# A change to a kernel

A Trainium2 kernel in raw Bass. Each change is traced through the code before it is run; then its result is given, and at the end why.

## The inputs

From the reference program:

~~~python
D_MODEL = 1024
BATCH = 1
SEQ = 256
DEPTH = 2
GRID_W = 64
CTX_LEN = 256
N_MIXERS = 2
EPS = 1e-6
MLA_HEADS = 16
Q_LORA = 512
KV_LORA = 256
QK_NOPE = 64
QK_ROPE = 32
V_HEAD = 64
ROPE_THETA = 10000.0
Q_BLOCK = 128
SSD_EXPAND = 2
SSD_INNER = SSD_EXPAND * D_MODEL
SSD_HEADDIM = 64
SSD_HEADS = SSD_INNER // SSD_HEADDIM
SSD_GROUPS = 4
SSD_STATE = 128
SSD_CONV = 5
SSD_CONV_DIM = SSD_INNER + 2 * SSD_GROUPS * SSD_STATE
SSD_IN_DIM = SSD_INNER + SSD_CONV_DIM + 2 * SSD_HEADS
CHUNK = 128
FFN_HIDDEN = ((8 * D_MODEL // 3 + 255) // 256) * 256
kernel_name = "hybrid_mla_ssd_diffusion_block"
_drawn_inputs = setup_inputs
def setup_inputs(seed: int = 0) -> dict:
    key = jax.random.key(seed)
    ks = jax.random.split(key, 32)
    NA = (DEPTH + 1) // 2
    NB = DEPTH // 2
    f32 = jnp.float32
    nrm = lambda k, shape, s: jax.random.normal(k, shape, f32) * s
    gain = lambda k, shape: 1.0 + 0.02 * jax.random.normal(k, shape, f32)
    dt0 = jnp.exp(jax.random.uniform(ks[22], (NB, 2, SSD_HEADS), f32, math.log(1e-3), math.log(1e-1)))
    return {
        "x": nrm(ks[0], (BATCH, SEQ, D_MODEL), 1.0),
        "c": nrm(ks[1], (BATCH, D_MODEL), 1.0),
        "ctx": nrm(ks[2], (BATCH, CTX_LEN, D_MODEL), 1.0),
        "c_ctx": nrm(ks[3], (D_MODEL,), 1.0),
        "ada_w": nrm(ks[4], (DEPTH, D_MODEL, 6 * D_MODEL), D_MODEL ** -0.5),
        "ada_b": nrm(ks[5], (DEPTH, 6 * D_MODEL), 0.02),
        "norm_mix": gain(ks[6], (DEPTH, D_MODEL)),
        "norm_ffn": gain(ks[7], (DEPTH, D_MODEL)),
        "ffn_w1": nrm(ks[8], (DEPTH, D_MODEL, FFN_HIDDEN), D_MODEL ** -0.5),
        "ffn_w3": nrm(ks[9], (DEPTH, D_MODEL, FFN_HIDDEN), D_MODEL ** -0.5),
        "ffn_w2": nrm(ks[10], (DEPTH, FFN_HIDDEN, D_MODEL), FFN_HIDDEN ** -0.5),
        "mla_w_in": nrm(ks[11], (NA, D_MODEL, Q_LORA + KV_LORA + QK_ROPE), D_MODEL ** -0.5),
        "mla_q_norm": gain(ks[12], (NA, Q_LORA)),
        "mla_w_uq": nrm(ks[13], (NA, Q_LORA, MLA_HEADS * (QK_NOPE + QK_ROPE)), Q_LORA ** -0.5),
        "mla_kv_norm": gain(ks[14], (NA, KV_LORA)),
        "mla_w_ukv": nrm(ks[15], (NA, KV_LORA, MLA_HEADS * (QK_NOPE + V_HEAD)), KV_LORA ** -0.5),
        "mla_w_o": nrm(ks[16], (NA, MLA_HEADS * V_HEAD, D_MODEL), (MLA_HEADS * V_HEAD) ** -0.5),
        "ssd_w_in": nrm(ks[17], (NB, D_MODEL, SSD_IN_DIM), D_MODEL ** -0.5),
        "ssd_conv_w": nrm(ks[18], (NB, SSD_CONV, SSD_CONV_DIM), SSD_CONV ** -0.5),
        "ssd_conv_b": nrm(ks[19], (NB, SSD_CONV_DIM), 0.02),
        "ssd_dt_bias": dt0 + jnp.log(-jnp.expm1(-dt0)),
        "ssd_a_log": jnp.log(jax.random.uniform(ks[20], (NB, 2, SSD_HEADS), f32, 1.0, 16.0)),
        "ssd_d": gain(ks[21], (NB, SSD_HEADS)),
        "ssd_norm": gain(ks[23], (NB, SSD_INNER)),
        "ssd_w_o": nrm(ks[24], (NB, SSD_INNER, D_MODEL), SSD_INNER ** -0.5),
        "final_norm": gain(ks[25], (D_MODEL,)),
    }
def setup_inputs(seed=0):
    import zlib
    import numpy as np
    out = dict(_drawn_inputs(seed))
    spreads = {}
    factors = {'norm_mix': 4.543,
     'norm_ffn': 2.882,
     'mla_q_norm': 8.0,
     'mla_kv_norm': 8.0,
     'ssd_conv_b': 25.156,
     'ssd_d': 64.0,
     'ssd_norm': 36.174,
     'final_norm': 8.308}
    for name, (base, spread) in spreads.items():
        noise = np.random.default_rng([zlib.crc32(name.encode()), seed]).standard_normal(out[name].shape)
        drawn = base * np.exp(spread * noise) if base else spread * noise
        out[name] = __import__('jax').numpy.asarray(drawn.astype(out[name].dtype))
    for name, factor in factors.items():
        out[name] = (out[name] * factor).astype(out[name].dtype)
    return out
~~~

## The kernel

This version passes the check below. Parts that the changes do not touch are left out, as marked.

~~~python
import numpy as np
D = 1024
CTX = 256
LAT = 256
TOK = CTX + LAT
KD = D // 128
HEADS = 16
ROPE = 32
QKD = 96
KQ = 512 // 128
KKV = 256 // 128
HID = 2816
KH = HID // 128
SH = 32
GH = 8
GROUPS = 4
GW = GH * 64
INNER = 2048
KI = INNER // 128
EPS = 1e-6
GRID_W = 64
PAR = {}
_at = 0
for _name, _n in (("c", 8), ("cctx", 8), ("ada_b", 96), ("norm_mix", 16), ("norm_ffn", 16), ("q_norm", 4),
                  ("kv_norm", 2), ("conv_w", 120), ("conv_b", 24), ("ssd_norm", 16), ("final", 8)):
    PAR[_name] = _at
    _at += _n
NPAR = _at
TAB = {"ident": 0, "gt": 128, "lt": 256, "le": 384, "ge": 512, "swap": 640, "cos": 768, "sin": 1024}
NTAB = 1280
IN = 0
VB = IN + KD
HP = VB + 2
WO = HP + 16
F0 = WO + 8
G0 = F0 + 2 * KH
BC = G0 + 3 * KD
DT = BC + 8
XS = DT + 1
ZS = XS + 16
SO = ZS + 16
F1 = SO + 2 * KD
G1 = F1 + 2 * KH
NBLK = G1 + 3 * KD
ADA0 = 16
# ... lines 46 to 52 stand in the diff
X_BANK = (5, 6, 7, 0)
PT_BANK = (5, 6, 2)
def g0(m):
    return G0 + 3 * m
def block_cols():
    cols = [1024] * NBLK
    for n in range(IN, IN + KD):
        cols[n] = 896
    for n in range(HP, HP + 16):
        cols[n] = 512
    cols[DT] = 512
    return cols
COLS = block_cols()
# ... lines 66 to 72 stand in the diff
SPLIT = {3: (5, 6, 7), 4: (7,)}
NB = [sum(k for v, k in enumerate(NORM_K[:w]) if v not in SPLIT and v != 2) for w in range(len(NORM_K) + 1)]
DONE = [len([v for v in range(w) if v not in SPLIT]) for w in range(len(NORM_K) + 1)]
def pooled(w):
    return NORM_K[w] - len(SPLIT[w]) if w in SPLIT else NORM_K[w] - 1
USED = [len([v for v in range(w) if v not in (0, 5) and v not in SPLIT]) for w in range(len(NORM_K) + 1)]
SQ = [sum(pooled(v) if v in SPLIT else NORM_K[v] for v in range(w) if v not in (0, 5)) for w in range(len(NORM_K) + 1)]
SHARED = (0, 6)
ACC = [6, 6, 6, 6, 3, 6, 6, 6]
ODD = [sum(NORM_K[v] // 2 for v in range(w) if v in SHARED) for w in range(len(NORM_K) + 1)]
NORM_BANK = [6, 7, 6, 6, 6, 6, 6, 6]
SQ_AT = {(3, 5): 2, (3, 6): 3, (3, 7): 4, (4, 7): 2}
HALF = ((1, 0, CTX), (0, CTX, TOK))
ADD1, ADD2, ADD3, ADD4 = 11, 20, 28, 36
def z_bank(t):
    return 4 + t % 2 if t < 4 else 5
SO_ORDER = [(m, 0) for m in range(4)] + [(m, 1) for m in range(4)] + [(m, r) for m in range(4, 8) for r in range(2)]
C_BANK = (6, 7, 0, 1)
def conv_bank(t):
    return X_BANK[t % 4] if t >= 8 else C_BANK[t - 4] if t >= 4 else (0, 1, 4, 5)[t]
def conv_block(t):
    return BC + t if t < 8 else XS + t - 8
def conv_splits(t):
    first = ([BC + 4, BC + 5], [BC + 6, BC + 7], [DT], [XS], [XS + 1], [XS + 2], [XS + 3], [])
    return first[t] if t < 8 else [XS + t - 4]
SO_BANK = (0, 1, 2, 3, 5, 7, 4, 0)
STATE_TILES = (((0, 0), (1, 2), (2, 4)), ((0, 1), (1, 3), (3, 5)))
def late(t, k):
    return t >= k if isinstance(t, int) else True
def program(nc, a, out):
    import concourse.bass as bass
    from concourse import mybir
    from contextlib import ExitStack
    f32, f32r = mybir.dt.float32, mybir.dt.float32r
    ALU, ACT, AX = mybir.AluOpType, mybir.ActivationFunctionType, mybir.AxisListType
    MUL, ADD, SUB = ALU.mult, ALU.add, ALU.subtract
    ds = bass.ds
    with ExitStack() as fixed:
        def sb(name, shape, dt=f32, stack=fixed):
            return stack.enter_context(nc.sbuf_tensor(name, shape, dt))
        def sem(name):
            return fixed.enter_context(nc.semaphore(name))
# ... lines 115 to 138 left out
            cgh, cgl = (sb(f"c_gained_{p}", [128, KKV, TOK], f32r, ph) for p in ("hi", "lo"))
        with ExitStack() as ph:
            Hmh, Hml = (sb(f"mla_h_{p}", [128, KD, TOK], f32r, ph) for p in ("hi", "lo"))
            Oh, Ol = Hmh, Hml
            cq = sb("cq", [128, KKV, TOK], f32, ph)
            vec_mla = sb("vec_weights", [128, 2, 1024], f32, ph)
            prod_mla = sb("vec_products", [128, 1024], f32, ph)
            kf = sb("k_heads", [128, 4, TOK], f32, ph)
            cnh, cnl = (sb(f"c_normed_{p}", [128, KQ + KKV, TOK], f32r, ph) for p in ("hi", "lo"))
# ... lines 148 to 159 left out
            H0h, H0l = (sb(f"ffn0_h_{p}", [128, KD, TOK], f32r, ph) for p in ("hi", "lo"))
            U0h, U0l = (sb(f"ffn0_hidden_{p}", [128, KH, TOK], f32r, ph) for p in ("hi", "lo"))
# ... lines 162 to 167 left out
                H1h, H1l = (sb(f"ssd_h_{p}", [128, KD, TOK], f32r, ph2) for p in ("hi", "lo"))
# ... lines 169 to 177 left out
                Hyh, Hyl = (sb(f"y_{p}", [128, KI, LAT], f32r, ph2) for p in ("hi", "lo"))
# ... lines 179 to 204 left out
            H2h, H2l = (sb(f"ffn1_h_{p}", [128, KD, LAT + 2], f32r, ph) for p in ("hi", "lo"))
            U1h, U1l = (sb(f"ffn1_hidden_{p}", [128, KH, LAT], f32r, ph) for p in ("hi", "lo"))
# ... lines 207 to 209 left out
        w_hi, w_lo, w_used = sem("w_hi"), sem("w_lo"), sem("w_used")
# ... lines 211 to 252 left out
        def _(sp):
            def load(n, s, dst_cols, src):
                if late(n, RING):
                    sp.wait_ge(w_lo, n - RING + 1)
                sp.dma_start(raw[s % RING][:, 0:dst_cols], src).then_inc(raw_loaded[s % RING], 16)
            def one(name, t):
                return a[name][ds(t, 1), :, :].rearrange("o p n -> (o p) n")
            def vec(v, dst):
                if late(v, 2):
                    sp.wait_ge(vec_used, v - 1)
                sp.dma_start(dst, one("vec_w", v)).then_inc(vec_in[v % 2], 16)
            def ada_start(q):
                sp.dma_start(astart[:, 2 * q:2 * q + 2, :], a["ada_w"][2 * q:2 * q + 2, :, :].rearrange("o p n -> p o n")).then_inc(ada_first[q], 16)
            sp.dma_start(par[:, :], a["par"]).then_inc(par_in, 16)
            for i in range(2):
                sp.dma_start(X[:, 4 * i:4 * i + 4, :], a["xT"][:, 4 * i:4 * i + 4, :]).then_inc(x_in[i], 16)
            ada_start(0)
            sp.dma_start(tab[:, :], a["tab"]).then_inc(inputs_in, 16)
            ada_start(1)
            ada_start(2)
            ada_start(3)
            load(IN, IN, 896, one("w_in", 0))
            load(IN + 1, IN + 1, 896, one("w_in", 1))
            ada_start(4)
            ada_start(5)
            load(IN + 2, IN + 2, 896, one("w_in", 2))
            load(IN + 3, IN + 3, 896, one("w_in", 3))
            ada_start(6)
            ada_start(7)
            load(IN + 4, IN + 4, 896, one("w_in", 4))
            sp.dma_start(crow[:, :, :], a["crow"]).then_inc(crow_in, 16)
            vec(0, vec_mla[:, 0, :])
            vec(1, vec_mla[:, 1, :])
            for t in range(5, 8):
                load(IN + t, IN + t, 896, one("w_in", t))
            sp.dma_start(rows[:, :], a["rows"]).then_inc(inputs_in, 16)
            for t in range(2):
                load(VB + t, VB + t, 1024, one("w_uv", t))
            for t in range(2):
                vec(2 + t, vec_mla[:, t, :])
            for b in range(4):
                load(HP + b, HP + b, 512, one("w_heads", b))
            vec(4, vec_mla[:, 0, :])
            load(HP + 4, HP + 4, 512, one("w_heads", 4))
            vec(5, vec_mla[:, 1, :])
            for b in range(5, 8):
                load(HP + b, HP + b, 512, one("w_heads", b))
            at = VEC_HEADS
            for i in range(HEADS):
                b = i + 8
                if b < 16:
                    load(HP + b, HP + b, 512, one("w_heads", b))
                elif i - 8 < 4:
                    t = i - 8
                    load(WO + t, WO + t, 1024, one("w_o", t))
                if i in VEC_STEPS:
# ... lines 309 to 315 stand in the diff
                load(F0 + 2 * j, F0 + 2 * u, 1024, one("w1", j))
                load(F0 + 2 * j + 1, F0 + 2 * u + 1, 1024, one("w3", j))
            def two(j):
                for r in range(2):
                    sp.wait_ge(vec_used, VEC_FFN + 2 * j + r - 1)
                    sp.dma_start(vec_w[r], one("vec_w", VEC_FFN + 2 * j + r)).then_inc(vec_in[r], 16)
            both(0, 0)
            both(1, 1)
            sp.wait_ge(h_lo, 16)
            for u in range(2):
                both(2 + u, u)
                two(u)
            with sp.Fori(2, KH // 2) as i:
                for u in range(2):
                    both(2 * i + u, u)
                    two(2 * i + u - 2)
            K3 = ((0, 8), (8, 16), (16, KH))
            for m in range(8):
                for r, (k0, k1) in enumerate(K3):
                    load(g0(m) + r, g0(m) + r, 128 * (k1 - k0), one("w2", m)[:, 128 * k0:128 * k1])
                    if 3 * m + r in (1, 3, 6, 9, 12, 15, 18, 21):
                        two(KH - 2 + (1, 3, 6, 9, 12, 15, 18, 21).index(3 * m + r))
            for t in range(8):
                load(BC + t, BC + t, 1024, one("w_xbc", t))
            load(DT, DT, 512, a["w_dt"])
            with sp.Fori(0, 4) as i:
                for u in range(4):
                    load(XS + 4 * i + u, XS + u, 1024, one("w_xbc", 8 + 4 * i + u))
            with sp.Fori(0, 4) as i:
                for u in range(4):
                    load(ZS + 4 * i + u, ZS + u, 1024, one("w_z", 4 * i + u))
            with sp.Fori(0, 4) as i:
                for u in range(4):
                    load(SO + 4 * i + u, SO + u, 1024, one("w_so", 4 * i + u))
            with sp.Fori(0, KH // 2) as i:
                for u in range(2):
                    load(F1 + 4 * i + 2 * u, F1 + 2 * u, 1024, one("w1", KH + 2 * i + u))
                    load(F1 + 4 * i + 2 * u + 1, F1 + 2 * u + 1, 1024, one("w3", KH + 2 * i + u))
            with sp.Fori(0, 2) as i:
                for u in range(4):
                    for r, (k0, k1) in enumerate(K3):
                        load(G1 + 12 * i + 3 * u + r, G1 + 3 * u + r, 128 * (k1 - k0), one("w2", 8 + 4 * i + u)[:, 128 * k0:128 * k1])
            for k in range(KD):
                sp.wait_ge(out_done, k + 1)
# ... lines 360 to 362 left out
        def _(pool):
# ... lines 364 to 462 left out
            pool.wait_ge(w_used, ZS)
# ... lines 464 to 487 left out
        def _(act):
            A = nc.scalar.activation
            def hi(n, s):
                if isinstance(n, int) and n >= NBLK:
                    return
                act.wait_ge(raw_loaded[s % RING], 4 * (n - s % RING) + 16)
                if late(n, RING):
                    act.wait_ge(w_used, n - RING + 1)
                c = COLS[s]
                A(wh[s % RING][:, 0:c], raw[s % RING][:, 0:c], ACT.Copy).then_inc(w_hi, 1)
            def square(w, k, src):
                m = SQ[w] + k
                if k >= 2:
                    act.wait_ge(sq_used, m - 1 - USED[w])
                else:
                    act.wait_ge(sum_done, DONE[w])
                A(T[:, m % 2, 0:src.shape[-1]], src, ACT.Square).then_inc(sq_ready, 1)
            def squares(w, m, q0, c0):
                act.wait_ge(added, q0 + m + 1)
                square(w, m, X[:, m, c0:TOK])
            def rms(w, n, dim):
                act.wait_ge(sum_done, DONE[w] + 1)
                if w >= 1:
                    act.wait_ge(inv, DONE[w])
                A(T[:, 4, 0:n], bank[NORM_BANK[w]][:, 0:n], ACT.Sqrt, bias=eps[:, 0:1], scale=1.0 / dim).then_inc(root, 1)
            def sqrt_table(i):
                A(spare[:, i:i + 1], eps[:, 0:1], ACT.Sqrt)
            def square_half(w, i, m, h, count):
                act.wait_ge(added, count)
                _, c0, c1 = HALF[h]
                A(T[:, SQ_AT[w, m], c0:c1], X[:, m, c0:c1], ACT.Square).then_inc(h_sq, 1)
            def rms_half(w, h):
                _, c0, c1 = HALF[h]
                act.wait_ge(h_sum, 2 * (w - 3) + h + 1)
                A(T[:, 4, c0:c1], bank[6 + h][:, 0:256], ACT.Sqrt, bias=eps[:, 0:1], scale=1.0 / D).then_inc(h_root, 1)
            def his_half(w, h, ks, hdst, gn, shift):
                m, c0, c1 = HALF[h]
                b = 2 * (w - 3) + h
                for k in ks:
                    if k % 2 == 0:
                        act.wait_ge(h_nv, 4 * b + k // 2 + 1)
                        A(hdst[:, k, c0:c1], T[:, 2 + k // 2 % 2, c0:c1], ACT.Identity, bias=shift(k, m)).then_inc(h_hi, 1)
                    else:
                        act.wait_ge(h_nx, 4 * b + k // 2 + 1)
                        v = T[:, 6 + k // 2 % 2, c0:c1]
                        A(v, v, ACT.Identity, bias=shift(k, m), scale=gn(k, m)).then_inc(h_odd, 1)
                        act.wait_ge(h_odd, 4 * b + k // 2 + 1)
                        A(hdst[:, k, c0:c1], v, ACT.Copy).then_inc(h_hi, 1)
            def norm_halves(w, n, base, hdst, gn, shift):
                S = len(SPLIT[w])
                for i, m in enumerate(SPLIT[w]):
                    square_half(w, i, m, 0, base + i + 1)
                hi(n, n)
# ... lines 541 to 554 stand in the diff
                t0 = groups[0][1]
                for k in ks or range(NORM_K[w]):
                    act.wait_ge(nv, NB[w] + k + 1)
                    for g, (m, c0, c1) in enumerate(groups):
                        v = T[:, 2 + k % 2, c0 - t0:c1 - t0]
                        if shift is None:
                            ins = A(hdst(k, c0, c1), v, ACT.Copy)
                        else:
                            ins = A(hdst(k, c0, c1), v, ACT.Identity, bias=shift(k, m))
                    ins.then_inc(nhi, 1)
            def his_shared(w, groups, hdst, gn, shift):
                t0, t1 = groups[0][1], groups[-1][2]
                for k in range(NORM_K[w]):
                    if k % 2 == 0:
                        act.wait_ge(nv, NB[w] + k + 2)
                        for m, c0, c1 in groups:
                            v = T[:, 2 + k // 2 % 2, c0 - t0:c1 - t0]
                            if shift is None:
                                ins = A(hdst(k, c0, c1), v, ACT.Copy)
                            else:
                                ins = A(hdst(k, c0, c1), v, ACT.Identity, bias=shift(k, m))
                    else:
                        act.wait_ge(nx, ODD[w] + k // 2 + 1)
                        for m, c0, c1 in groups:
                            v = T[:, 6 + k // 2 % 2, c0 - t0:c1 - t0]
                            if shift is None:
                                ins = A(v, v, ACT.Copy, scale=gn(k, m))
                            else:
                                ins = A(v, v, ACT.Identity, bias=shift(k, m), scale=gn(k, m))
                        ins.then_inc(nodd, 1)
                        act.wait_ge(nodd, ODD[w] + k // 2 + 1)
                        ins = A(hdst(k, t0, t1), T[:, 6 + k // 2 % 2, 0:t1 - t0], ACT.Copy)
                    ins.then_inc(nhi, 1)
            act.wait_ge(par_in, 16)
            act.wait_ge(ones_set, 1)
            A(scm[:, :, 0:2].rearrange("p k s -> p s k"), par[:, 0:16].rearrange("p (s k) -> p s k", s=2), ACT.Silu).then_inc(silu_c, 1)
            act.wait_ge(ones_set, 3)
            sqrt_table(0)
            for k in range(KD):
                if k % 4 == 0:
                    act.wait_ge(x_in[k // 4], 16)
                A(T[:, k, :], X[:, k, :], ACT.Square).then_inc(x_sq, 1)
            rms(0, TOK, D)
# ... lines 598 to 762 left out
            for m in range(5):
                hi(WO + m + RING, WO + m + RING)
# ... lines 765 to 788 left out
            def z_out(t):
                act.wait_ge(w_used, ZS + t + 1)
                A(zs[:, t, :], bank[z_bank(t)][:, 0:LAT], ACT.Copy).then_inc(z_cp, 1)
                hi(ZS + t + 4, ZS + t + 4)
# ... lines 793 to 921 left out
            for m in range(8):
# ... lines 923 to 932 left out
                else:
                    hi(SO + 2 * m - 8, SO + 2 * m - 8)
                    hi(SO + 2 * m - 7, SO + 2 * m - 7)
# ... lines 936 to 942 left out
            for n in range(8, 12):
                hi(SO + n, SO + n)
# ... lines 945 to 952 left out
            for m in range(1, 8):
                if m in (1, 2, 4, 5):
                    n = SO + 12 + (1, 2, 4, 5).index(m)
                    hi(n, n)
                if m == 6:
                    hi(SO + 16, SO + 16)
                    hi(SO + 17, SO + 17)
                if m == 7:
                    hi(SO + 18, SO + 18)
                gained_hi(m)
                squares(6, m, ADD2, CTX)
            hi(SO + 19, SO + 19)
# ... lines 965 to 983 left out
        def _(dve):
            V = nc.vector
            def lo(n, s):
                if isinstance(n, int) and n >= NBLK:
                    return
                dve.wait_ge(w_hi, n + 1)
                c = COLS[s]
                V.tensor_tensor(wl[s % RING][:, 0:c], raw[s % RING][:, 0:c], wh[s % RING][:, 0:c].bitcast(f32), SUB).then_inc(w_lo, 1)
# ... lines 992 to 994 left out
            def norm(w, src, nk, groups, gn, hdst, ldst, shift, between=lambda k: None):
# ... lines 996 to 1002 left out
                def value(k):
                    if k >= (4 if shared else 2):
                        dve.wait_ge(nlo, b + k - (3 if shared else 1))
                    for m, c0, c1 in groups:
                        ins = V.scalar_tensor_tensor(T[:, slot(k), c0 - t0:c1 - t0], src(k, c0, c1), gn(k, m),
                                                     T[:, 5, c0 - t0:c1 - t0], MUL, MUL)
                    ins.then_inc(nv, 2 if shared else 1)
                def low(k):
                    dve.wait_ge(nhi, b + k + 1)
                    if shared and k % 2:
                        V.tensor_tensor(ldst(k, t0, t1), T[:, 6 + k // 2 % 2, 0:t1 - t0], hdst(k, t0, t1).bitcast(f32), SUB).then_inc(nlo, 1)
                        return
                    for m, c0, c1 in groups:
                        v, h = T[:, slot(k), c0 - t0:c1 - t0], hdst(k, c0, c1).bitcast(f32)
                        if shift is None:
                            ins = V.tensor_tensor(ldst(k, c0, c1), v, h, SUB)
                        else:
                            ins = V.scalar_tensor_tensor(ldst(k, c0, c1), v, shift(k, m), h, ADD, SUB)
                    ins.then_inc(nlo, 1)
                if shared:
                    value(0)
                    for k in range(0, nk, 2):
                        if k + 2 < nk:
                            value(k + 2)
# ... lines 1027 to 1030 left out
                value(0)
                for k in range(1, nk):
                    between(k - 1)
                    value(k)
# ... lines 1035 to 1037 left out
            def ada_rows(g, used, acc):
                dve.wait_ge(ada_used, used)
# ... lines 1040 to 1042 left out
            def ada_out(g, layer, it):
                dve.wait_ge(row_tr, g + 1)
                V.tensor_tensor(mod[layer][:, ds(4 * it, 4), :], bank[7][:, 256:384].rearrange("p (m c) -> p m c", c=32)[:, :, 0:2],
                                par[:, ds(PAR["ada_b"] + 48 * layer + 4 * it, 4)].unsqueeze(2).to_broadcast([128, 4, 2]), ADD).then_inc(mod_ev, 1)
            def matvec(v, r, buf, prod, layer, t):
# ... lines 1048 to 1050 left out
                for s, (dst, done) in enumerate(((prod[:, :], vec_out), (buf, vec_used))):
                    m = mod[layer][:, ds(t, 1), s:s + 1].rearrange("p t s -> p (t s)")
                    V.scalar_tensor_tensor(dst, buf, 1.0, crow[:, s, :], MUL, MUL, accum_out=m).then_inc(done, 1)
            def matvec_mla(v):
                matvec(v, v % 2, vec_mla[:, v % 2, :], prod_mla, 0, ADA0 + v)
            def bias(layer, t0, t1, vectors):
                dve.wait_ge(vec_used, vectors)
                ab = par[:, PAR["ada_b"] + 48 * layer + t0:PAR["ada_b"] + 48 * layer + t1]
                V.tensor_tensor(mod[layer][:, t0:t1, :], mod[layer][:, t0:t1, :],
                                ab.unsqueeze(2).to_broadcast([128, t1 - t0, 2]), ADD).then_inc(vec_bias, 1)
            def gains(which, layer, chunk, name, ready, groups, k):
                dve.wait_ge(ready, groups)
                g = par[:, PAR[name] + 8 * layer:PAR[name] + 8 * layer + 8]
                V.scalar_tensor_tensor(gain[which][:, :, :], mod[layer][:, 8 * chunk:8 * chunk + 8, :], 1.0,
# ... lines 1065 to 1188 left out
            def head(i, v):
# ... lines 1190 to 1198 left out
                if i in ROPE_STEPS:
# ... lines 1200 to 1216 left out
            inverse(0, 1)
            inverse(0, 2)
            lo(HP + 7, HP + 7)
            for i in range(HEADS):
                head(i, VEC_HEADS + VEC_STEPS.index(i) if i in VEC_STEPS else None)
            out_low(15)
            bias(0, 16, 24, 8)
            dve.wait_ge(vec_bias, 1)
            def add(used, m, u, layer, chunk, groups):
                dve.wait_ge(w_used, used)
                for src, c0, c1 in groups:
                    x = X[:, ds(m, 1), c0:c1].rearrange("p o t -> p (o t)")
                    b0 = c0 - groups[0][1]
                    ins = V.scalar_tensor_tensor(x, bank[u][:, b0:b0 + c1 - c0],
                                                 mod[layer][:, ds(8 * chunk + m, 1), src], x, MUL, ADD)
                ins.then_inc(added, 1)
            def add_half(ready, count, m, o, h, layer, chunk):
                dve.wait_ge(ready, count)
                src, c0, c1 = HALF[h]
                V.scalar_tensor_tensor(X[:, m, c0:c1], o[:, 0:256], mod[layer][:, 8 * chunk + m, src:src + 1],
                                       X[:, m, c0:c1], MUL, ADD).then_inc(added, 1)
            def norm_halves(w, n, base, lat_outs, used, gn, hdst, ldst, shift):
                S = SPLIT[w]
                layer, chunk = 0, 2 if w == 3 else 5
                def inverse(h):
                    _, c0, c1 = HALF[h]
                    dve.wait_ge(h_root, 2 * (w - 3) + h + 1)
                    V.reciprocal(T[:, 5, c0:c1], T[:, 4, c0:c1]).then_inc(h_inv, 1)
                    dve.wait_ge(h_inv, 2 * (w - 3) + h + 1)
                def value(h, k):
                    m, c0, c1 = HALF[h]
                    if k >= 4:
                        dve.wait_ge(h_lo, 8 * (2 * (w - 3) + h) + k - 3)
                    V.scalar_tensor_tensor(T[:, 2 + k // 2 % 2, c0:c1], X[:, k, c0:c1], gn(k, m), T[:, 5, c0:c1], MUL, MUL).then_inc(h_nv, 1)
                def low(h, k):
                    m, c0, c1 = HALF[h]
                    dve.wait_ge(h_hi, 8 * (2 * (w - 3) + h) + k + 1)
                    hk = hdst[:, k, c0:c1].bitcast(f32)
                    if k % 2:
                        V.tensor_tensor(ldst[:, k, c0:c1], T[:, 6 + k // 2 % 2, c0:c1], hk, SUB).then_inc(h_lo, 1)
                    else:
                        V.scalar_tensor_tensor(ldst[:, k, c0:c1], T[:, 2 + k // 2 % 2, c0:c1], shift(k, m), hk, ADD, SUB).then_inc(h_lo, 1)
# ... lines 1259 to 1283 stand in the diff
                for k in range(0, KD, 2):
                    if k + 2 < KD:
                        value(1, k + 2)
                    low(1, k)
                    low(1, k + 1)
# ... lines 1289 to 1295 stand in the diff
            for i, m in enumerate(SPLIT[3]):
                add_half(half_out, i + 1, m, bank[1 + i], 0, 0, 2)
            norm_halves(3, F0 + 1, 5, (bank[4], bank[5], bank[0]), WO + 6, lambda k, m: gain[1][:, k, m:m + 1],
                        H0h, H0l, lambda k, m: mod[0][:, 24 + k, m:m + 1])
            def hidden(j, g, u, nt, Uh, Ul, n, s):
                lo(n + 4, s + 4)
                dve.wait_ge(w_used, n + 2)
                dve.wait_ge(silu_done, g + 1)
                if late(g, 2):
                    dve.wait_ge(hid_lo, g - 1)
                V.tensor_tensor(T[:, 2 + u, 0:nt], bank[3 + 2 * u][:, 0:nt], T[:, u, 0:nt], MUL).then_inc(hid_f, 1)
                lo(n + 5, s + 5)
                dve.wait_ge(hid_hi, g + 1)
                V.tensor_tensor(Ul[:, ds(j, 1), :].rearrange("p o t -> p (o t)"), T[:, 2 + u, 0:nt],
                                Uh[:, ds(j, 1), :].rearrange("p o t -> p (o t)").bitcast(f32), SUB).then_inc(hid_lo, 1)
            for j in range(4):
                hidden(j, j, j % 2, TOK, U0h, U0l, F0 + 2 * j, F0 + 2 * j)
                for r in range(2):
                    matvec(VEC_FFN + 2 * j + r, r, vec_w[r], vec_prod, 0, 40 + 2 * j + r)
            bias(0, 40, 48, VEC_FFN + 8)
            with dve.Fori(2, KH // 2) as i:
                for u in range(2):
                    j = 2 * i + u
                    hidden(j, j, u, TOK, U0h, U0l, F0 + 4 * i + 2 * u, F0 + 2 * u)
                    for r in range(2):
                        matvec(VEC_FFN + 2 * j + r, r, vec_w[r], vec_prod, 1, 2 * j + r - 8)
            for m in range(7):
                for n in range(g0(m), g0(m + 1)):
                    if n == g0(m) + 2:
                        if m == 0:
                            dve.wait_ge(vec_bias, 3)
                        add(g0(m) + 3, m, m % 2, 0, 5, both)
                    lo(n + RING, n + RING)
                if m < 6:
                    for r in range(2):
                        matvec(VEC_FFN + 2 * (KH + m) + r, r, vec_w[r], vec_prod, 1, 2 * (KH + m) + r - 8)
                if m == 5:
                    bias(1, 0, 48, VEC)
                    gains(2, 1, 1, "norm_mix", vec_bias, 4, 3)
                    gains(3, 1, 4, "norm_ffn", vec_bias, 4, 4)
            add_half(half_out, 4, 7, bank[1], 0, 0, 5)
            norm_halves(4, BC + 1, ADD1 + 7, (bank[2],), g0(7) + 1, lambda k, m: gain[2][:, k, m:m + 1],
                        H1h, H1l, lambda k, m: mod[1][:, k, m:m + 1])
# ... lines 1339 to 1404 left out
            def states(e):
                g, d_ = divmod(e, 2)
                dve.wait_ge(st_cp, e + 1)
                dve.wait_ge(st_mm, 3 * e + 3)
                dtot = et[:, 320 + 32 * d_ + GH * g:320 + 32 * d_ + GH * g + GH]
                if e >= 2:
                    dve.wait_ge(y_off, 2 * (e // 2))
                V.tensor_tensor(heads64(T[:, 6, :]), heads64(bank[0][:, :]), per_head(dtot), MUL).then_inc(st_dec, 1)
                dve.wait_ge(st_dec, e + 1)
                if e >= 2:
                    dve.wait_ge(off_mm, 2 * e - 2)
                V.tensor_tensor(hst[:, e % 2, 1, :], T[:, 6, :], bank[1][:, :], ADD).then_inc(st_sum, 1)
            def carried(e):
                g, d_ = divmod(e, 2)
                for z in range(2):
                    c = z if d_ == 0 else 1 - z
                    dve.wait_ge(off_mm, 2 * e + z + 1)
                    ec = per_head(et[:, 192 + 64 * c + 32 * d_ + GH * g:192 + 64 * c + 32 * d_ + GH * g + GH])
                    y, src = Y[:, 2 * (g % 2) + c, :], heads64(bank[2 + z][:, :])
                    if d_ == 0:
                        if g >= 2:
                            dve.wait_ge(yt_mm, 2 * g - 2)
                        V.tensor_tensor(heads64(y), src, ec, MUL).then_inc(off_rd, 1)
                    else:
                        dve.wait_ge(st_sum, e + 1)
                        if 2 * g + z >= 1:
                            dve.wait_ge(y_off, 2 * g + z)
                        V.tensor_tensor(heads64(T[:, 6, :]), src, ec, MUL).then_inc(off_rd, 1)
                        dve.wait_ge(off_rd, 2 * e + z + 1)
                        V.tensor_tensor(y, y, T[:, 6, :], ADD).then_inc(y_off, 1)
            def undecayed(m):
                g, c = divmod(m, 2)
                dve.wait_ge(gb, m + 1)
                dve.wait_ge(gf, m + 1)
                V.tensor_tensor(T[:, 2:4, :], T[:, 2:4, :], T[:, 4:6, :], ADD).then_inc(gd, 1)
            def decayed(m):
                dve.wait_ge(gd, m + 1)
                dve.wait_ge(dec_exp, 2 * m + 2)
                if m >= 2:
                    dve.wait_ge(dg_mm, m - 1)
                V.tensor_tensor(weights_at(m % 2), E[:, :, :], T[:, 2:4, :].rearrange("p a (h q) -> p (a h) q", q=128), MUL).then_inc(wf, 1)
            def add_diagonal(m):
                g, c = divmod(m, 2)
                y = Y[:, 2 * (g % 2) + c, :]
                dve.wait_ge(yx, m + 1)
                dve.wait_ge(dg_mm, m + 1)
                V.tensor_tensor(y, y, bank[4][:, :], ADD).then_inc(y_done, 1)
            def gate(m):
                g, c = divmod(m, 2)
                dve.wait_ge(yt_mm, m + 1)
                dve.wait_ge(z_done, g + 1)
                z = zs[:, 4 * g:4 * g + 4, 128 * c:128 * c + 128]
                V.tensor_tensor(z, bank[4][:, :].rearrange("p (f q) -> p f q", q=128), z, MUL).then_inc(yt_done, 1)
            def gated_los(g):
                for k in range(4 * g, 4 * g + 4):
                    dve.wait_ge(hy_hi, k + 1)
                    V.scalar_tensor_tensor(hyl(k), zs[:, k, :], par[:, PAR["ssd_norm"] + k:PAR["ssd_norm"] + k + 1],
                                           hyh(k).bitcast(f32), MUL, SUB).then_inc(hy_lo, 1)
            def scale_add(m):
                dve.wait_ge(w_used, SO + (5 + m if m < 4 else 2 * m + 2))
                V.tensor_tensor(T[:, 2 + m % 2, 0:LAT], bank[SO_BANK[m]][:, 0:LAT], T[:, 5, 0:LAT], MUL).then_inc(so_scaled, 1)
                dve.wait_ge(so_scaled, m + 1)
                V.scalar_tensor_tensor(X[:, m, CTX:TOK], T[:, 2 + m % 2, 0:LAT], mod[1][:, 16 + m, 0:1],
                                       X[:, m, CTX:TOK], MUL, ADD).then_inc(added, 1)
            states(0)
            lo(ZS + 4, ZS + 4)
            lo(ZS + 5, ZS + 5)
            undecayed(0)
            carried(0)
            decayed(0)
# ... lines 1475 to 1496 stand in the diff
                lo(SO + n, SO + n)
            inverse_root(5, LAT)
            dve.wait_ge(inv, DONE[5] + 1)
            xlat = [(0, CTX, TOK)]
            dve.wait_ge(h2_hi, 1)
            V.tensor_tensor(H2l[:, :, LAT:LAT + 2], mod[1][:, 24:32, :], H2h[:, :, LAT:LAT + 2].bitcast(f32), SUB).then_inc(h2_lo, 1)
            def gained_lo(m):
                dve.wait_ge(h2_hi, m + 2)
                V.scalar_tensor_tensor(H2l[:, m, 0:LAT], X[:, m, CTX:TOK], gain[3][:, m, 0:1], H2h[:, m, 0:LAT].bitcast(f32),
                                       MUL, SUB).then_inc(h2_lo, 1)
            for m in range(8):
                scale_add(m)
                if m:
                    gained_lo(m - 1)
                if m in (1, 2, 3, 4):
                    lo(SO + 11 + m, SO + 11 + m)
                if m == 5:
                    lo(SO + 16, SO + 16)
                    lo(SO + 17, SO + 17)
                if m == 6:
                    lo(SO + 18, SO + 18)
            gained_lo(7)
            lo(SO + 19, SO + 19)
            inverse_root(6, LAT)
            dve.wait_ge(inv, DONE[6] + 1)
            def hidden_low(j, u):
                dve.wait_ge(hid_hi, KH + j + 1)
                V.tensor_tensor(U1l[:, ds(j, 1), :].rearrange("p o t -> p (o t)"), T[:, 2 + u, 0:LAT],
                                U1h[:, ds(j, 1), :].rearrange("p o t -> p (o t)").bitcast(f32), SUB).then_inc(hid_lo, 1)
            def hidden_scaled(j, u, n, s):
                dve.wait_ge(w_used, n + 1)
                dve.wait_ge(silu_done, KH + j - 1)
                V.tensor_tensor(T[:, 6 + u, 0:LAT], bank[2 + 2 * u][:, 0:LAT], T[:, 5, 0:LAT], MUL).then_inc(f1_scaled, 1)
                V.tensor_copy(shift_out[:, u, 0:1], bank[2 + 2 * u][:, LAT:LAT + 1]).then_inc(f1_scaled, 1)
                if late(j, 1):
                    hidden_low(j - 1, 1 - u)
                lo(n + 4, s + 4)
                dve.wait_ge(w_used, n + 2)
                V.tensor_tensor(T[:, 2 + u, 0:LAT], bank[3 + 2 * u][:, 0:LAT], T[:, 5, 0:LAT], MUL).then_inc(f3_scaled, 1)
                V.tensor_copy(shift_out[:, u, 1:2], bank[3 + 2 * u][:, LAT:LAT + 1]).then_inc(f3_scaled, 1)
                lo(n + 5, s + 5)
                dve.wait_ge(f3_scaled, 2 * j + 2)
# ... lines 1539 to 1559 left out
        def _(pe):
# ... lines 1561 to 1598 left out
            def half_sum(w, h):
                _, c0, c1 = HALF[h]
                S = SPLIT[w]
                pe.wait_ge(sq_used, SQ[w] + pooled(w) - USED[w])
                mm(bank[6 + h][:, 0:256], ones[:, :], T[:, ACC[w], c0:c1], start=True, stop=False)
                for i, m in enumerate(S):
                    pe.wait_ge(h_sq, 6 * (w - 3) + len(S) * h + i + 1)
                    last = mm(bank[6 + h][:, 0:256], ones[:, :], T[:, SQ_AT[w, m], c0:c1], start=False, stop=i == len(S) - 1)
# ... lines 1607 to 1788 left out
            def head(i):
# ... lines 1790 to 1796 left out
                if i in ROPE_STEPS:
# ... lines 1798 to 1813 left out
                if i in ROPE_STEPS:
# ... lines 1815 to 1819 left out
            def wo_part(k0, k1):
                pe.wait_ge(q_nope, HEADS)
                pe.wait_ge(w_lo, WO + 1)
                pe.wait_ge(o_lo, 4 * k1)
                for k in range(k0, k1):
                    w = slice(128 * k, 128 * k + 128)
                    last = three(bank[7][:, :], wh[WO % RING][:, w], wl[WO % RING][:, w], Oh[:, k, :], Ol[:, k, :], k == 0, k == KD - 1)
# ... lines 1827 to 1844 left out
            for m in range(1, 5):
                if m >= 3:
                    pe.wait_ge(added, m - 1)
                tile(WO + m, WO + m, bank[m % 2][:, :], lambda k: Oh[:, k, :], lambda k: Ol[:, k, :], 0, 8, True, True).then_inc(w_used, 1)
            for h, banks in ((0, (1, 2, 3)), (1, (4, 5, 0))):
                _, c0, c1 = HALF[h]
                for m, b in zip(SPLIT[3], banks):
                    if b < 2:
                        pe.wait_ge(added, 5 - b)
                    tile(WO + m, WO + m, bank[b][:, 0:256], lambda k: Oh[:, k, c0:c1], lambda k: Ol[:, k, c0:c1],
# ... lines 1855 to 1964 left out
            def z_tile(t):
                if t >= 2:
                    pe.wait_ge(z_cp, t - 1 if t < 4 else t)
                tile(ZS + t, ZS + t, bank[z_bank(t)][:, 0:LAT], lambda k: H1h[:, k, CTX:TOK],
# ... lines 1969 to 1977 left out
            def states(e):
                g, d_ = divmod(e, 2)
                if e:
                    pe.wait_ge(st_sum, e)
                for s, (tt, _row) in enumerate(STATE_TILES[d_]):
                    i = 3 * e + s
                    pe.wait_ge(xs_f, i + 1)
                    mm(bank[s // 2][:, :], Bt[:, tt, g, :], xsf[i % 6], start=s != 1, stop=s != 0).then_inc(st_mm, 1)
            def carried(e):
                g, d_ = divmod(e, 2)
                for z in range(2):
                    c = z if d_ == 0 else 1 - z
                    pe.wait_ge((st_cp, st_sum)[z], e + 1)
                    if e:
                        pe.wait_ge(off_rd, 2 * e + z - 1)
                    cs = slice(128 * c, 128 * c + 128)
                    mm(bank[2 + z][:, :], CT[:, g, cs], hst[:, e % 2, z, :], start=True, stop=True).then_inc(off_mm, 1)
# ... lines 1995 to 2011 left out
            def out_part(n, m, w0, k0, nk, first, final):
                pe.wait_ge(w_lo, SO + n + 1)
                sl = (SO + n) % RING
# ... lines 2015 to 2030 left out
            states(0)
# ... lines 2032 to 2039 left out
            carried(0)
            states(1)
# ... lines 2042 to 2045 left out
            carried(1)
            for m in range(8):
                if m < 6:
                    states(m + 2)
# ... lines 2050 to 2058 left out
                if m < 6:
                    carried(m + 2)
# ... lines 2061 to 2123 left out
def lay_out(i):
# ... lines 2125 to 2154 left out
    o["w_o"] = tiles(i["mla_w_o"][0])
# ... lines 2156 to 2177 left out
~~~

## The check

Each version is built for the chip and then run in the instruction-level simulator with its race detector on. The run must end, and the outputs must be finite and agree with the reference within bounds. A version can fail by a data race, a semaphore race, a deadlock, NaN or inf, wrong values, a read of memory that it has not written, or a refusal by the build. The simulator fills memory that was never written with NaN and refuses most reads of bytes that still belong to an earlier tile.

## Change 1, to the kernel above

~~~diff
--- before.py
+++ after.py
@@ -46,7 +46,7 @@
 VEC = 80
 VEC_IN = 3
 VEC_HEADS = 6
-VEC_OUT = 18
+VEC_OUT = 14
 VEC_FFN = 24
 RING = 4
 CB_BANK = (1, 4)
@@ -66,7 +66,7 @@
 HEAD_BLOCKS = [("K", 0), ("C", 0), ("A", 0), ("B", 0)] + [(kind, g) for g in range(1, 4) for kind in "ACKB"]
 ROPE_STEPS = [b - 3 for b, (kind, g) in enumerate(HEAD_BLOCKS) if kind == "C" and g]
 WO_PART = {12: (0, 4), 13: (4, 6), 15: (6, 7)}
-VEC_STEPS = [i for i in range(15) if i not in ROPE_STEPS]
+VEC_STEPS = [i for i in range(15) if i not in ROPE_STEPS and i not in (3, 7, 11, 13)]
 def q_slot(h):
     return h % 6
 NORM_K = [8, 2, 4, 8, 8, 0, 8, 8]
@@ -309,7 +309,7 @@
                     vec(at, vec_mla[:, at % 2, :])
                     at += 1
             for t in range(4, 8):
-                for v in ((VEC_OUT, VEC_OUT + 1), (VEC_OUT + 2, VEC_OUT + 3), (VEC_OUT + 4,), (VEC_OUT + 5,))[t - 4]:
+                for v in range(VEC_OUT + (0, 2, 4, 7)[t - 4], VEC_OUT + (2, 4, 7, 10)[t - 4]):
                     vec(v, vec_mla[:, v % 2, :])
                 load(WO + t, WO + t, 1024, one("w_o", t))
             def both(j, u):
@@ -541,14 +541,14 @@
                 if S == 3:
                     square_half(w, 0, 5, 1, base + 4)
                 rms_half(w, 0)
-                his_half(w, 0, (0, 1), hdst, gn, shift)
+                hi(n + 1, n + 1)
+                his_half(w, 0, (0, 1, 2, 3), hdst, gn, shift)
                 if S == 3:
                     square_half(w, 1, 6, 1, base + 5)
-                hi(n + 1, n + 1)
-                his_half(w, 0, (2, 3), hdst, gn, shift)
+                his_half(w, 0, (4, 5), hdst, gn, shift)
+                hi(n + 2, n + 2)
+                his_half(w, 0, (6, 7), hdst, gn, shift)
                 square_half(w, S - 1, 7, 1, base + 2 * S)
-                hi(n + 2, n + 2)
-                his_half(w, 0, (4, 5, 6, 7), hdst, gn, shift)
                 rms_half(w, 1)
                 his_half(w, 1, range(KD), hdst, gn, shift)
             def his(w, groups, hdst, shift, ks=None):
@@ -1259,25 +1259,25 @@
                 if len(S) == 3:
                     add_half(w_used, used, 5, lat_outs[0], 1, layer, chunk)
                 dve.wait_ge(added, base + len(S))
+                lo(n, n)
                 inverse(0)
                 value(0, 0)
                 value(0, 2)
-                if len(S) == 3:
-                    add_half(w_used, used + 1, 6, lat_outs[1], 1, layer, chunk)
                 low(0, 0)
                 low(0, 1)
-                lo(n, n)
                 value(0, 4)
                 low(0, 2)
                 low(0, 3)
+                if len(S) == 3:
+                    add_half(w_used, used + 1, 6, lat_outs[1], 1, layer, chunk)
+                value(0, 6)
                 lo(n + 1, n + 1)
-                add_half(w_used, used + 2, 7, lat_outs[-1], 1, layer, chunk)
-                value(0, 6)
                 low(0, 4)
                 low(0, 5)
-                lo(n + 2, n + 2)
+                add_half(w_used, used + 2, 7, lat_outs[-1], 1, layer, chunk)
                 low(0, 6)
                 low(0, 7)
+                lo(n + 2, n + 2)
                 dve.wait_ge(added, base + 2 * len(S))
                 inverse(1)
                 value(1, 0)
@@ -1289,7 +1289,7 @@
             for m in range(5):
                 add(WO + m + 1, m, m % 2 if m else 7, 0, 2, both)
                 lo(WO + m + RING, WO + m + RING)
-                for v in ((VEC_OUT, VEC_OUT + 1), (VEC_OUT + 2, VEC_OUT + 3), (VEC_OUT + 4,), (VEC_OUT + 5,), ())[m]:
+                for v in range(VEC_OUT + 2 * m, VEC_OUT + 2 * m + 2):
                     matvec_mla(v)
             bias(0, 24, 40, 24)
             gains(1, 0, 4, "norm_ffn", vec_bias, 2, 2)
@@ -1475,22 +1475,27 @@
             states(1)
             undecayed(1)
             carried(1)
-            for m in range(8):
-                if m < 7:
-                    decayed(m + 1)
-                if m < 6:
-                    states(m + 2)
-                    lo(ZS + 6 + 2 * m, ZS + 6 + 2 * m)
-                    undecayed(m + 2)
-                else:
-                    lo(ZS + 6 + 2 * m, ZS + 6 + 2 * m)
+            for m in range(6):
+                decayed(m + 1)
+                states(m + 2)
+                lo(ZS + 6 + 2 * m, ZS + 6 + 2 * m)
+                undecayed(m + 2)
                 add_diagonal(m)
                 lo(ZS + 7 + 2 * m, ZS + 7 + 2 * m)
-                if m in (2, 4, 6):
+                if m in (2, 4):
                     gated_los(m // 2 - 1)
                 gate(m)
-                if m < 6:
-                    carried(m + 2)
+                carried(m + 2)
+            decayed(7)
+            add_diagonal(6)
+            lo(SO + 2, SO + 2)
+            gate(6)
+            lo(SO + 3, SO + 3)
+            add_diagonal(7)
+            gated_los(2)
+            gate(7)
+            lo(SO + 4, SO + 4)
+            lo(SO + 5, SO + 5)
             lo(SO + 6, SO + 6)
             gated_los(3)
             for n in range(7, 12):
~~~

### Trace

1. The hunks in order.
   - a: `VEC_OUT` goes from 18 to 14.
   - b: `VEC_STEPS` also drops steps 3, 7, 11, 13.
   - c: in the SP queue, the vectors loaded before `load(WO + t, ...)` for t = 4..7 become `VEC_OUT + (0, 2, 4, 7)` up to `VEC_OUT + (2, 4, 7, 10)`. It touches `vec_mla`, `vec_in`, `vec_used`, `raw`, `raw_loaded`.
   - d: ScalarE `norm_halves` moves `hi(n+1)` and `hi(n+2)` among the `his_half` and `square_half` calls.
   - e: VectorE `norm_halves` moves `lo(n)`, `lo(n+1)`, `lo(n+2)`, `add_half` and `value(0, 6)`.
   - f: VectorE's `for m in range(5)` loop takes vectors `VEC_OUT + 2 * m` and the one after it, two per trip.
   - g: the eight-trip scan loop becomes six trips plus an unrolled tail, with `lo(SO+2..5)`, `gated_los(2)` and `gate(6)` reordered.

2. Hunks a and b, counts. `HEAD_BLOCKS` has C at indices 1, 5, 9, 13, so `ROPE_STEPS` is 2, 6, 10. The old `VEC_STEPS` has 15 - 3 = 12 entries, vectors 6..17, matching 18. The new list is 0, 1, 4, 5, 8, 9, 12, 14: eight entries, vectors 6..13, matching 14. On SP `at` starts at `VEC_HEADS` = 6 and runs through 13. VectorE uses `VEC_HEADS + VEC_STEPS.index(i)`, the same numbers. The two sides agree.

3. Is `bias(0, 16, 24, 8)` still covered? It waits `vec_used` >= 8, and tile `ADA0 + v` for tiles 16..23 means vectors 0..7. Vectors 6 and 7 are consumed at steps 0 and 1. Covered. `bias(0, 24, 40, 24)` needs vectors through 23; hunk f supplies 14 + 2m and 15 + 2m for m = 0..4, that is 14..23. Totals close.

4. Hunk b on SP, the waits. `vec(v)` waits `sp.wait_ge(vec_used, v - 1)`, so vector v - 2 must have been consumed. At step 12, vec(12) needs `vec_used` 11, vector 10 consumed at step 8. At step 14, vec(13) needs 12, vector 11 at step 9. Each consumption lies several steps behind, so the head loop has no new wait on its own future.

5. Hunk c against hunk f, first trip. SP at t = 4 runs vec(14) waiting for 13, and vec(15) waiting for 14; both are met by the heads' matvecs. It then runs `load(WO + 4)`, waiting for `w_lo` >= WO + 1. VectorE at m = 0 runs `add`, then `lo(WO + 4)`, then matvec 14 and 15. The load precedes everything that needs it.

6. Next trip. SP at t = 5 runs vec(16) waiting for `vec_used` 15 and vec(17) waiting for 16; matvecs 14 and 15 of m = 0 give those. Then comes `load(WO + 5)`. VectorE at m = 1 runs `lo(WO + 5)` and matvecs 16 and 17, leaving `vec_used` at 18. Good so far.

7. Third trip. SP at t = 6 takes `range(14 + 4, 14 + 7)` = 18, 19, 20, all ahead of `load(WO + 6)`.
   - vec(18) waits for 17 and vec(19) for 18: both met after m = 1.
   - vec(20) waits for `vec_used` >= 19, which means vector 18 must be consumed.
   Question: where is vector 18 consumed? In hunk f, at m = 2, as `VEC_OUT + 2 * 2`, after `lo(WO + m + RING, WO + m + RING)`, which is `lo(WO + 6)`.

8. What does `lo(WO + 6)` need? `dve.wait_ge(w_hi, n + 1)`, that is WO + 7. ScalarE reaches it by `hi(WO + 6)`, in its `for m in range(5)` loop (`hi(WO + m + RING, ...)` at m = 2). That waits `raw_loaded[s % RING]` >= `4 * (n - s % RING) + 16`, which includes the increment of 16 from `load(WO + 6)`. SP has not issued that load: it stands behind vec(20) on the same queue.

9. The cycle: SP waits at vec(20) for matvec 18; VectorE waits in `lo(WO + 6)` for ScalarE's `hi(WO + 6)`; ScalarE waits for the load of WO + 6; the load is behind SP's wait. Could `vec_used` reach 19 some other way? Each `matvec` increments it once (s = 0 signals `vec_out`, s = 1 signals `vec_used`), and `bias(0, 24, 40, 24)` fits one per vector. Matvec 18 is that increment. VectorE's queue is strict FIFO (the Trainium skill's TensorE page), so matvec 18 cannot pass the blocked `lo`.

10. Check against the old numbering. t = 6 loaded only vector 22, waiting for 21, which is vector 20 consumed at m = 1. So the older order had no such cycle; the third vector at t = 6 creates it. With only two buffers in `vec_mla[:, v % 2, :]`, the wait is also genuinely needed for buffer reuse.

11. Hunks d and e, briefly. VectorE `lo(n)` waits for `hi(n)`, issued on ScalarE after the first-half squares, before `rms_half(w, 0)`; those need `added` up to base + S, already waited for. `value(0, 6)` needs `h_lo` of 8 * (2 * (w - 3)) + 3, given by low 0..2. ScalarE `hi(n + 1)` precedes the `his_half` calls for k = 0..3, and VectorE's `lo(n + 1)` comes after low(0, 3). `square_half(w, 1, 6, 1, ...)` comes after k = 3, and its `add_half` follows low(0, 3). The half-1 squares land in columns CTX..TOK and the half-0 values in 0..CTX, so T slots 2..4 do not overlap.

12. Hunk g: the tail still issues SO + 2 through SO + 5 in order, then SO + 6. `gate(6)` now precedes `gated_los(2)`, but they address zs rows 12..15 and 8..11. Part of ScalarE's matching order is left out, so this part stays open; it lies far after step 9.

13. Forecast: the kernel hangs in the `w_o` section at block WO + 6, on every schedule, since every link is an in-order wait. Nothing printed in the earlier changed places fails before it.

Verdict before the run: it deadlocks (chance of passing: 3 in 100).

### Result

The version deadlocked.

~~~text
DeadlockException: Deadlock detected!
simulate(): machine quiescent with 6 timeline(s) still parked — deadlock:
  Core 0: ACT waits for SP, SP waits for DVE, DVE waits for ACT.
  The program has branches, so an instruction said to be still to come may never run.
  Core 0: ACT is stuck at I-1756 (EventSemaphore, just before kernel.py:497): raw_loaded0 (Sem100) is 128 and must be >= 144. SP I-167 (DMACopy, kernel.py:257) would add 16, but comes 1 instruction after I-165, where SP is stuck; 18 more instructions would add to it.
  Core 0: SP is stuck at I-165 (DMACopy, kernel.py:263): vec_used (Sem124) is 18 and must be >= 19. DVE I-3699 (TensorScalarPtr, kernel.py:1053) would add 1, but comes 3 instructions after I-3695, where DVE is stuck; 29 more instructions would add to it.
  Core 0: DVE is stuck at I-3695 (TensorTensor, kernel.py:991): w_hi (Sem104) is 32 and must be >= 33. ACT I-1757 (Activation, kernel.py:497) would add 1, but comes 1 instruction after I-1756, where ACT is stuck; 118 more instructions would add to it.
  Core 0: PE is stuck at I-6595 (EventSemaphore, just before kernel.py:1568): added (Sem182) is 3 and must be >= 4. DVE I-3706 (TensorScalarPtr, kernel.py:1230) would add 1, but comes 8 instructions after I-3695, where DVE is stuck; 32 more instructions would add to it.
  Core 0: PL is stuck at I-815 (EventSemaphore, just before kernel.py:376): sq_ready (Sem133) is 8 and must be >= 9. ACT I-1760 (Activation, kernel.py:504) would add 1, but comes 3 instructions after I-1756, where ACT is stuck; 25 more instructions would add to it.
~~~

## Trying a fix

Steps 7 to 9 found this cycle: SP's `vec_used` 18 of 19 is `vec(20)`, DVE's `w_hi` 32 of 33 is `lo(WO + 6)`, and ACT's `raw_loaded0` 128 of 144 is `load(WO + 6)`. `vec(22)` would block WO + 7 likewise. Issuing each block load before its vectors mends both.

~~~diff
--- before.py
+++ after.py
@@ -310,7 +310,7 @@
                     at += 1
             for t in range(4, 8):
+                load(WO + t, WO + t, 1024, one("w_o", t))
                 for v in range(VEC_OUT + (0, 2, 4, 7)[t - 4], VEC_OUT + (2, 4, 7, 10)[t - 4]):
                     vec(v, vec_mla[:, v % 2, :])
-                load(WO + t, WO + t, 1024, one("w_o", t))
             def both(j, u):
                 load(F0 + 2 * j, F0 + 2 * u, 1024, one("w1", j))
~~~

The loads of WO + 4 to WO + 7 need `w_lo` only up to WO + 4, reached before the five-trip loop. Then `vec(20)` needs trip 2 and `vec(23)` trip 3, both possible once their blocks are loaded; F0 is first needed at trip 4. Counts and buffer waits stay. The main risk is a second cycle in the rewritten scan tail, whose PE and ScalarE order is partly left out, or in `norm_halves`. Chance of passing: 77 in 100.

The patched version passed the check.

The pass confirms that moving the load ahead removes the cycle. The try moves only that line, so all ten vectors keep change 1's grouping, two per trip stay on VectorE, and both buffer waits remain; this cures the fault. Each pair or trio of vectors now queues behind its block's load. That `w_lo` reaches WO + 4 before the five-trip loop rests on left-out lines. Hunks d, e and g were not tested alone, and the patched version was not run on a chip.

## Why change 1 failed

The rule comes from the code and the message: on an in-order queue, a buffer-reuse wait hangs when the consumer it waits for needs a load queued behind that wait. Before the change, the one vector at t = 6, vector 22, waited for vector 20, consumed at m = 1, ahead of `lo(WO + 6)`. A chip would be expected to hang as well (inferred, not run): the Trainium skill's page on debugging hangs names unsatisfiable semaphore waits as a cause.

The trace in hindsight. The forecast was right. Steps 7 to 9 decided it, naming vec(20), block WO + 6 and all three links; step 6's count of 18 is the printed `vec_used`. Steps 4 and 5 took the consumption of vectors 6 to 13 from left-out lines of the head; the printed 18 fits it. Step 12 left the scan tail open because part of ScalarE's matching order is not printed. The patched version keeps that tail and the `norm_halves` hunks of step 11, so the simulator found no fault in either; the chip is not settled by that.

To carry over. When DMA loads on one in-order queue are regrouped, check for each buffer-reuse wait that the consumer it waits for does not itself sit behind a load queued after that wait; here two vectors ahead of the third block's load were safe and a third was not.
